# A change to a kernel

A Trainium2 kernel in raw Bass. Each change is traced through the code before it is run; then its result is given, and at the end why.

## The inputs

From the reference program:

~~~python
D_MODEL = 1024
BATCH = 1
SEQ = 512
DEPTH = 1
DEC_BATCH = 1
DEC_SEQ = 256
PAST_LEN = 128
A_HEADS = 4
A_HD = 64
A_VD = 2 * A_HD
A_ROT = A_HD // 4
A_THETA = 500000.0
Q_BLOCK = 128
R_HEADS = 4
R_DK = 64
R_DV = 2 * R_DK
R_CHUNK = 128
R_THETA = 10000.0
N_GROUPS = 4
EXPERTS_PER_GROUP = 8
N_EXPERTS = N_GROUPS * EXPERTS_PER_GROUP
TOP_K = 2
D_EXPERT = 512
EXPERT_BLOCK = 256
EPS = 1e-6
A_QK_W = A_HEADS * 2 * A_HD
A_V_W = A_HEADS * A_VD
R_QK_W = R_HEADS * R_DK
R_V_W = R_HEADS * R_DV
IN_WIDTHS = (A_QK_W, A_QK_W, A_V_W, R_QK_W, R_QK_W, R_V_W, R_V_W, D_MODEL, D_MODEL)
D_IN = sum(IN_WIDTHS)
kernel_name = 'hybrid_diffattn_retention_hmoe'
_drawn_inputs = setup_inputs
def setup_inputs(seed: int = 0) -> dict:
    key = jax.random.key(seed)
    ks = jax.random.split(key, 24)
    f32 = jnp.float32
    def nrm(k, shape, scale):
        return jax.random.normal(k, shape, f32) * scale
    base_decay = jnp.log(-jnp.log1p(-(2.0 ** (-5.0 - jnp.arange(R_HEADS, dtype=f32)))))
    return {
        'x_prompt': nrm(ks[0], (BATCH, SEQ, D_MODEL), 1.0),
        'x_sample': nrm(ks[1], (DEC_BATCH, DEC_SEQ, D_MODEL), 1.0),
        'attn_norm_g': 1.0 + nrm(ks[2], (DEPTH, D_MODEL), 0.02),
        'w_in': nrm(ks[3], (DEPTH, D_MODEL, D_IN), D_MODEL ** -0.5),
        'lam_q1': nrm(ks[4], (DEPTH, A_HD), 0.1),
        'lam_k1': nrm(ks[5], (DEPTH, A_HD), 0.1),
        'lam_q2': nrm(ks[6], (DEPTH, A_HD), 0.1),
        'lam_k2': nrm(ks[7], (DEPTH, A_HD), 0.1),
        'subln_g': 1.0 + nrm(ks[8], (DEPTH, A_VD), 0.02),
        'ret_decay_f': base_decay[None, :] + nrm(ks[9], (DEPTH, R_HEADS), 0.05),
        'ret_decay_b': base_decay[None, :] + nrm(ks[10], (DEPTH, R_HEADS), 0.05),
        'w_pa': nrm(ks[11], (DEPTH, A_V_W, D_MODEL), A_V_W ** -0.5),
        'w_pb': nrm(ks[12], (DEPTH, R_V_W, D_MODEL), R_V_W ** -0.5),
        'w_out': nrm(ks[13], (DEPTH, D_MODEL, D_MODEL), D_MODEL ** -0.5),
        'ffn_norm_g': 1.0 + nrm(ks[14], (DEPTH, D_MODEL), 0.02),
        'w_rg': nrm(ks[15], (DEPTH, D_MODEL, N_GROUPS), D_MODEL ** -0.5),
        'b_rg': nrm(ks[16], (DEPTH, N_GROUPS), 0.01),
        'w_re': nrm(ks[17], (DEPTH, N_GROUPS, D_MODEL, EXPERTS_PER_GROUP), D_MODEL ** -0.5),
        'b_re': nrm(ks[18], (DEPTH, N_GROUPS, EXPERTS_PER_GROUP), 0.01),
        'w1': nrm(ks[19], (DEPTH, N_EXPERTS, D_MODEL, D_EXPERT), D_MODEL ** -0.5),
        'w3': nrm(ks[20], (DEPTH, N_EXPERTS, D_MODEL, D_EXPERT), D_MODEL ** -0.5),
        'w2': nrm(ks[21], (DEPTH, N_EXPERTS, D_EXPERT, D_MODEL), D_EXPERT ** -0.5),
        'final_norm_g': 1.0 + nrm(ks[22], (D_MODEL,), 0.02),
    }
def setup_inputs(seed=0):
    import zlib
    import numpy as np
    out = dict(_drawn_inputs(seed))
    spreads = {}
    factors = {'subln_g': 2.948,
     'b_rg': 15.713,
     'b_re': 7.74,
     'final_norm_g': 22.544,
     'ffn_norm_g': 2.703}
    for name, (base, spread) in spreads.items():
        noise = np.random.default_rng([zlib.crc32(name.encode()), seed]).standard_normal(out[name].shape)
        drawn = base * np.exp(spread * noise) if base else spread * noise
        out[name] = jnp.asarray(drawn.astype(out[name].dtype))
    for name, factor in factors.items():
        out[name] = (out[name] * factor).astype(out[name].dtype)
    return out
~~~

## The kernel

This version passes the check below. Parts that the changes do not touch are left out, as marked.

~~~python
from contextlib import ExitStack
import concourse.bass as bass
from concourse import mybir
F32 = mybir.dt.float32
F32R = mybir.dt.float32r
I32 = mybir.dt.int32
U32 = mybir.dt.uint32
ALU = mybir.AluOpType
ACT = mybir.ActivationFunctionType
AX = mybir.AxisListType
P = 128
D = 1024
KC = D // P
SEQS = (512, 256)
T = sum(SEQS)
NT = T // P
H = 4
HD = 64
VD = 128
# ... lines 20 to 22 left out
NG, EPG = 4, 8
NE = NG * EPG
# ... lines 25 to 32 left out
KB = 1024
RELW = 7 * P
PIECE = 2048
RAWS = 6
HLS = 4
# ... lines 38 to 43 stand in the diff
                  ("cosR", 128), ("sinR", 128), ("e128", NE), ("grank", NG), ("erank", NE),
                  ("iota", P), ("thr", MAXB - 1), ("quart", 3), ("tok", NT)):
    _c[_name] = (_n, _n + _w)
    _n += _w
NCST = _n
def constants():
# ... lines 50 to 55 left out
    put("ident", np.eye(P))
# ... lines 57 to 75 left out
def hybrid_layer(nc, A):
    ctx = ExitStack()
    base = (nc.sbuf_base + 63) // 64 * 64
    RAW_O, HL_O, D_O, E_O = 0, 48 * KB, 112 * KB, 160 * KB
    def at(name, off, shape, dt=F32):
        return nc.alloc_sbuf_tensor_at(name, shape, dt, offset=base + off)
    raw = [at(f"raw{s}", RAW_O + s * 8 * KB, [P, PIECE]) for s in range(RAWS)]
    whi = [at(f"whi{s}", HL_O + s * 8 * KB, [P, PIECE], F32R) for s in range(HLS)]
    wlo = [at(f"wlo{s}", HL_O + (HLS + s) * 8 * KB, [P, PIECE], F32R) for s in range(HLS)]
    xTh = at("xTh", D_O, [P, KC, T], F32R)
    xTl = at("xTl", D_O + 24 * KB, [P, KC, T], F32R)
    oTh = [at(f"oTh{b}", D_O + b * 12 * KB, [P, H, T], F32R) for b in range(2)]
    oTl = [at(f"oTl{b}", D_O + (2 + b) * 12 * KB, [P, H, T], F32R) for b in range(2)]
# ... lines 89 to 104 left out
    rstd = small("rstd", [P, 32])
    rs_a = small("rs_a", [P, 32])
    gsub = small("gsub", [P, 1])
    lamv = small("lamv", [P, 4])
    decay = small("decay", [P, 8])
    mx = small("mx", [P, 2, 2])
# ... lines 111 to 123 left out
    F_O = off[0]
    FREE = 212800 - F_O
    assert FREE >= 36 * KB + 2400, FREE
    xin = at("xin", F_O, [P, NT, D])
    zst = [at(f"zst{s}", F_O + 24 * KB + s * 2 * KB, [P, 512]) for s in range(4)]
    junk = at("junk", F_O + 32 * KB, [P, D])
    rt_sq = at("rt_sq", F_O + 24 * KB, [P, D])
    zrow = at("zrow", F_O + 36 * KB, [P, 256])
    lamr = at("lamr", F_O + 36 * KB, [P, 4, HD])
    rt_v = at("rt_v", F_O + 32 * KB, [P, 4, 128])
    rt_p = at("rt_p", F_O + 36 * KB, [P, 4, 128])
    zqk = [at("zqk0", F_O, [P, 4, 1024]), at("zqk1", RAW_O, [P, 2, 1024])]
    zr = [at("zr0", F_O + 16 * KB, [P, 4, 512]), at("zr1", RAW_O + 8 * KB, [P, 2, 512])]
    zv = [at("zv0", HL_O + 24 * KB, [P, 4, 512]), at("zv1", RAW_O + 12 * KB, [P, 2, 512])]
    zvr = [at("zvr0", HL_O + 32 * KB, [P, 4, 512]), at("zvr1", RAW_O + 16 * KB, [P, 2, 512])]
    zgr = [at("zgr0", HL_O + 40 * KB, [P, 4, 512]), at("zgr1", RAW_O + 20 * KB, [P, 2, 512])]
    silu = [at("silu0", HL_O + 48 * KB, [P, 4, 512]), at("silu1", HL_O + 56 * KB, [P, 2, 512])]
    sqj = at("sqj", HL_O + 60 * KB, [P, 4, VD])
    qkT = at("qkT", HL_O, [P, 2, H, 512])
    rqkT = at("rqkT", HL_O + 16 * KB, [P, 2, 2, 512])
    wdec = at("wdec", RAW_O + 32 * KB, [P, H, RELW])
    prob = [at(f"prob{s}", F_O + s * 4 * KB, [P, 2, 512]) for s in range(2)]
# ... lines 146 to 153 stand in the diff
    xres = at("xres", F_O + 24 * KB, [P, D])
    g2 = at("g2", D_O + 40 * KB, [P, D])
    rT = at("rT", D_O + 44 * KB, [P, KC, P])
    rrow = [at(f"rrow{s}", F_O + (28 + 4 * s) * KB, [P, D]) for s in range(2)]
    wrt = at("wrt", F_O + 36 * KB, [P, KC, NG + NE])
    brt = at("brt", F_O + 36 * KB + 1280, [P, NG + NE])
    lg = at("lg", F_O + 36 * KB + 1536, [P, NT, NG + NE])
# ... lines 161 to 183 left out
    ehi = whi + [at(f"whi{s}", F_O + s % 4 * 8 * KB, [P, PIECE], F32R) for s in (4, 5)]
    elo = wlo + [at(f"wlo{s}", F_O + (2 + s % 4) * 8 * KB, [P, PIECE], F32R) for s in (4, 5)]
    ya = [[at(f"ya{t}{k}", RAW_O + (2 * t + k) * 4 * KB, [P, D]) for k in range(2)] for t in range(NT)]
# ... lines 187 to 189 left out
    ps = [ctx.enter_context(nc.psum_tensor(f"ps{i}", [P, 512], F32)) for i in range(8)]
# ... lines 191 to 193 left out
    ident = C("ident")
    z_d = nc.dram_tensor("z_scratch", [T, D_IN], F32, kind="Internal").ap()
    xn_d = nc.dram_tensor("xn_scratch", [T, D], F32, kind="Internal").ap()
    y_d = nc.dram_tensor("y_scratch", [NB * CAP, D], F32, kind="Internal").ap()
    def sem(name):
        return ctx.enter_context(nc.semaphore(name))
    with ctx:
# ... lines 201 to 204 left out
        s_raw = [sem(f"s_raw{s}") for s in range(RAWS)]
        s_hi = sem("s_hi")
        s_lo = sem("s_lo")
# ... lines 208 to 232 left out
        s_silu = sem("s_silu")
        s_rstd2 = sem("s_rstd2")
        s_ony = sem("s_ony")
        s_qT = sem("s_qT")
        s_qTc = sem("s_qTc")
        s_sc = sem("s_sc")
        s_mx = sem("s_mx")
        s_ex = sem("s_ex")
        s_a = sem("s_a")
        s_aT = sem("s_aT")
        s_aTc = sem("s_aTc")
        s_o = sem("s_o")
        s_oc = sem("s_oc")
        s_rs = sem("s_rs")
        s_rm = sem("s_rm")
        s_ry = sem("s_ry")
        s_ryc = sem("s_ryc")
        s_on = sem("s_on")
        s_oT = sem("s_oT")
        s_oTh = sem("s_oTh")
        s_oTl = sem("s_oTl")
        s_gl = [sem(f"s_gl{s}") for s in range(2)]
        s_gs = sem("s_gs")
# ... lines 256 to 309 left out
        w_pab = [A[n][0].rearrange("(h p) n -> p h n", p=P) for n in ("w_pa", "w_pb")]
        e_w = {"w1": A["w1"][0].rearrange("e (p c) f -> e p (c f)", c=KC),
               "w3": A["w3"][0].rearrange("e (p c) f -> e p (c f)", c=KC),
# ... lines 313 to 318 stand in the diff
            else:
                eng.wait_ge(s_lo, 5 * b + (PRE + j + (j == 0)))
        SEQ_T0 = (0, 4)
        SEQ_NT = (4, 2)
        ITS = [(s, h, qt) for s in range(2) for h in range(H) for qt in range(SEQ_NT[s])]
        def rotary(eng, link, v, half, cs, sn, tmp):
# ... lines 325 to 332 left out
            eng.tensor_tensor(x1, r[0], r[1], ALU.subtract)
            link(eng.tensor_tensor(x2_, r[2], r[3], ALU.add))
        @block.sync
        def _(sp):
# ... lines 337 to 340 left out
            sp.dma_start(gsub[:, :], A["subln_g"][0].rearrange("(p c) -> p c", c=1)).then_inc(s_par, 16)
# ... lines 342 to 347 left out
            def z_piece(i, j):
                c = bass.ds(i * 1024 + (j // 2) * 512, 512)
                sp.dma_start(raw[j][:, :].rearrange("p (c n) -> p c n", n=512),
# ... lines 351 to 353 left out
            def z_pieces(i):
                for j in range(4):
                    sp.wait_ge(s_lo, 4 * i + (j - 3))
# ... lines 357 to 359 left out
            def z_rows(s, dst, c0, n, done):
                t0, nt = SEQ_T0[s], SEQ_NT[s]
                rows = z_d[t0 * P:(t0 + nt) * P, :].rearrange("(t p) n -> p t n", p=P)
                sp.dma_start(dst[s][:, :, :], rows[:, :, c0:c0 + n]).then_inc(done[s], 16)
# ... lines 364 to 372 left out
            sp.wait_ge(s_lo, ZP)
# ... lines 374 to 378 left out
            def p_piece(p):
                slot = (3 + p) % RAWS
                dst = raw[slot][:, :].rearrange("p (c n) -> p c n", n=512)
                if p < 4:
                    src = w_pab[p % 2][:, :, (p // 2) * 512:(p // 2) * 512 + 512]
                else:
# ... lines 385 to 415 stand in the diff
            sp.dma_start(wrt[:, :, 0:NG], A["w_rg"][0].rearrange("(p c) g -> p c g", c=KC)).then_inc(s_rp, 16)
            for g in range(NG):
                sp.dma_start(wrt[:, :, NG + g * EPG:NG + (g + 1) * EPG],
# ... lines 419 to 428 left out
            def e_pieces(b, e):
                for j in range(6):
                    if not isinstance(b, int):
                        rest_done(sp, b - 1, j)
                    src = e_w[("w1", "w3", "w2")[j // 2]][bass.ds(e, 1), :, (j % 2) * PIECE:(j % 2 + 1) * PIECE]
                    sp.dma_start(raw[j][:, :], src[0]).then_inc(s_raw[j], 16)
            sp.wait_ge(s_lo, PRE)
# ... lines 436 to 451 left out
        def _(pe):
# ... lines 453 to 456 left out
            def input_columns(t):
                pe.wait_ge(s_xs, t + 1)
                for j in range(2):
# ... lines 460 to 462 left out
                    for c in range(4):
                        mm = pe.transpose(ps[4 + n % 4][:, c * P:(c + 1) * P],
                                          xin[:, t, 4 * j + c::KC], ident)
                    mm.then_inc(s_nT, 1)
# ... lines 467 to 469 left out
            def z_chunk(i, m):
                for t in range(NT):
# ... lines 472 to 480 left out
                    for j in range(2):
                        s = 2 * m + j
                        if t == 0:
                            pe.wait_ge(s_lo, 4 * i + (s + 1))
                        for k in range(4):
                            c = 4 * j + k
                            mm = split_mm(bank[:, :], xTh[:, c, t * P:(t + 1) * P], xTl[:, c, t * P:(t + 1) * P],
                                          whi[s][:, k * 512:(k + 1) * 512], wlo[s][:, k * 512:(k + 1) * 512],
                                          c == 0, c == KC - 1)
                        if t == NT - 1 and j == 0:
                            mm.then_inc(s_pe, 1)
                    mm.then_inc(s_zmm, 1)
# ... lines 493 to 497 left out
            def to_columns(s):
                for g in range(12):
# ... lines 500 to 502 left out
                    if g >= 2:
                        pe.wait_ge(s_qTc, G - 1)
                    for t in range(SEQ_NT[s]):
# ... lines 506 to 521 stand in the diff
                i1 = i0 + H * nt
                def scores(n):
                    _, h, qt = ITS[n]
                    if n >= 2:
# ... lines 526 to 532 stand in the diff
                    _, h, kt = ITS[n]
                    rows = slice((h % 2) * HD, (h % 2 + 1) * HD)
                    if n >= 1:
                        pe.wait_ge(s_rm, n)
                    pe.matmul(ps[6][:, 0:S], rqkT[rows, 1, h // 2, kt * P:(kt + 1) * P],
                              rqkT[rows, 0, h // 2, 0:S], start=True, stop=True).then_inc(s_rs, 1)
                def values(n):
                    _, h, qt = ITS[n]
                    pe.wait_ge(s_aTc, n + 1)
                    if n >= 1:
                        pe.wait_ge(s_oc, n)
                    for kt in range(nt):
                        mm = pe.matmul(ps[5][:, (n % 4) * VD:(n % 4 + 1) * VD],
                                       attT[n % 2][:, kt * P:(kt + 1) * P],
                                       zv[s][:, kt, h * VD:(h + 1) * VD], start=(kt == 0), stop=(kt == nt - 1))
                    mm.then_inc(s_o, 1)
                def ret_values(n):
                    _, h, kt = ITS[n]
                    pe.wait_ge(s_rm, n + 1)
                    if kt == 0 and 4 * s + h >= 1:
                        pe.wait_ge(s_ryc, 4 * s + h)
                    for qt in range(nt):
                        mm = pe.matmul(ps[7][:, qt * VD:(qt + 1) * VD], smk[n % 2][:, qt * P:(qt + 1) * P],
                                       zvr[s][:, kt, h * VD:(h + 1) * VD], start=(kt == 0 and qt == 0),
                                       stop=(kt == nt - 1 and qt == nt - 1), skip_group_check=True)
                    mm.then_inc(s_ry, 1)
# ... lines 559 to 561 left out
                scores(i0)
                for n in range(i0, i1):
# ... lines 564 to 566 left out
                    if n == i0:
                        pe.wait_ge(s_zlv[s], 16 * 3)
                    if n > i0:
                        values(n - 1)
                        ret_values(n - 1)
                    pe.wait_ge(s_a, n + 1)
                    if n >= 1:
                        pe.wait_ge(s_aTc, n)
# ... lines 575 to 580 stand in the diff
            attend(0, 0)
# ... lines 582 to 609 stand in the diff
                for j in range(2):
                    n = 2 * t + j
                    if n >= 2:
                        pe.wait_ge(s_mTl, n - 1)
                    for c in range(4):
                        mm = pe.transpose(ps[4 + n % 2][:, c * P:(c + 1) * P], mg[:, t, 4 * j + c::KC], ident)
                    mm.then_inc(s_mT, 1)
            def route_columns(t):
# ... lines 618 to 620 left out
                for j in range(2):
                    for c in range(4):
                        mm = pe.transpose(ps[j][:, c * P:(c + 1) * P], rrow[t % 2][:, 4 * j + c::KC], ident)
                    mm.then_inc(s_rTm, 1)
            def logits(t):
# ... lines 626 to 630 left out
                for c in range(KC):
                    mm = pe.matmul(ps[2][:, 0:NG + NE], rT[:, c, :], wrt[:, c, :],
                                   start=(c == 0), stop=(c == KC - 1))
                mm.then_inc(s_lg, 1)
            merged_to_columns(0)
            for t in range(NT):
# ... lines 637 to 639 left out
                for n in range(2):
                    if t >= 1:
                        pe.wait_ge(s_x2, 2 * t + n - 1)
                    for j in range(2):
                        p = 2 * n + j
                        if t == 0:
                            pe.wait_ge(s_lo, ZP + 4 + p + 1)
# ... lines 647 to 653 stand in the diff
                    mm.then_inc(s_w, 1)
                    if t >= 1 and n == 0:
                        route_columns(t - 1)
# ... lines 657 to 663 left out
            for u in range(1, NT + 1):
                mm = pe.matmul(ps[3][:, u * NE:(NT + 1) * NE], C("ones"), picked[:, 0:(NT + 1 - u) * NE],
                               start=False, stop=(u == NT), skip_group_check=True)
            mm.then_inc(s_rk, 1)
# ... lines 668 to 673 left out
            def x_to_columns(b, j):
                pe.wait_ge(s_gx, 16 * b + 16)
                for c in range(4):
                    mm = pe.transpose(ps[2 + j][:, c * P:(c + 1) * P], xg[:, 4 * j + c::KC], ident)
                mm.then_inc(s_eT, 1)
            def e_block(b, last):
                pe.wait_ge(s_eTl, 2 * b + 2)
                for m in range(2):
                    for j in range(2):
                        q = 2 * m + j
                        rest_done(pe, b, q)
                        for k in range(4):
                            c = 4 * j + k
                            mm = split_mm(ps[m][:, :], eTh[:, c, :], eTl[:, c, :],
                                          ehi[q][:, k * 512:(k + 1) * 512], elo[q][:, k * 512:(k + 1) * 512],
                                          c == 0, c == KC - 1)
                        if j == 0:
                            mm.then_inc(s_pe, 1)
                    mm.then_inc(s_h1, 1)
# ... lines 693 to 695 left out
                for c in range(4):
                    mm = pe.transpose(ps[4][:, c * P:(c + 1) * P], hh[:, c::4], ident)
                mm.then_inc(s_hT, 1)
# ... lines 699 to 702 left out
                for j in range(2):
# ... lines 704 to 712 left out
                    for k, n, w in parts:
                        c = 2 * j + k
                        mm = pe.matmul(ps[6 + n][:, :], hTl[:, c, :], ehi[q][:, w], start=False, stop=(c == 3))
                    if j == 0:
                        mm.then_inc(s_pe, 1)
                mm.then_inc(s_y, 1)
# ... lines 719 to 727 left out
        def _(act):
            def hi_piece(slot_raw, use, slot, freed=None):
                act.wait_ge(s_raw[slot_raw], 16 * use)
                if freed is not None:
                    act.wait_ge(*freed)
                act.activation(ehi[slot][:, :], raw[slot_raw][:, :], ACT.Copy).then_inc(s_hi, 1)
            act.wait_ge(s_lame, 1)
            act.activation(lamv[:, 2:4], lamv[:, 0:2], ACT.Exp).then_inc(s_lame, 1)
            act.activation(decay[:, :], decay[:, :], ACT.Exp).then_inc(s_decay, 1)
# ... lines 737 to 742 left out
            for t in range(NT):
                if t in (1, 3):
                    hi_piece(t // 2, 1, t // 2)
                act.mul(xin[:, t, :], xin[:, t, :], rstd[:, t:t + 1]).then_inc(s_xs, 1)
            for n in range(2 * NT):
                act.wait_ge(s_ntc, n + 1)
                act.activation(xTh[:, 4 * (n % 2):4 * (n % 2) + 4, (n // 2) * P:(n // 2 + 1) * P],
                               junk[:, (n % 2) * 512:(n % 2 + 1) * 512].rearrange("p (c k) -> p c k", k=P),
                               ACT.Copy).then_inc(s_nth, 1)
            def z_out(i, m, t):
# ... lines 753 to 757 left out
                act.activation(zst[k][:, :], ps[k][:, :], ACT.Copy).then_inc(s_zev, 1)
            def z_step(i, last=False):
                first = isinstance(i, int) and i == 0
                for m in range(2):
                    for t in range(NT):
                        z_out(i, m, t)
                        if t in (0, 2):
                            j = t // 2
                            if m == 0:
                                hi_piece(2 + j, i + 1, 2 + j,
                                         None if first else (s_zmm, 12 * i) if j else (s_pe, 2 * i))
                            elif not last:
                                hi_piece(j, i + 2, j, (s_zmm, 12 * i + 6) if j else (s_pe, 2 * i + 1))
# ... lines 771 to 774 left out
            act.activation(wdec[:, :, :], wdec[:, :, :], ACT.Exp).then_inc(s_wexp, 1)
            z_step(NCH // 2 - 1, last=True)
            act.wait_ge(s_gsub, 1)
            def columns_out(s):
                S = SEQ_NT[s] * P
                for g in range(12):
# ... lines 781 to 783 left out
                    dst = qkT[:, g // 4, g % 4, 0:S] if g < 8 else rqkT[:, (g - 8) // 2, g % 2, 0:S]
                    act.activation(dst, ps[4 + 2 * (g % 2)][:, 0:S], ACT.Copy).then_inc(s_qTc, 1)
            n_sq = [0]
            def square(src, col):
                q = n_sq[0]
                n_sq[0] += 1
                if q >= 4:
                    act.wait_ge(s_osq, q - 3)
                act.activation(sqj[:, q % 4, :], src, ACT.Square, accum_out=ssq[:, col:col + 1]).then_inc(s_osq, 1)
            def attend(s, i0):
                nt = SEQ_NT[s]
                S = nt * P
                i1 = i0 + H * nt
                def exps(n):
                    act.wait_ge(s_mx, n + 1)
# ... lines 799 to 816 stand in the diff
                        exps(n + 1)
                    if n == 2:
# ... lines 819 to 873 stand in the diff
                for j in range(2):
                    n = 2 * t + j
                    act.wait_ge(s_mT, n + 1)
                    if t >= 2:
                        act.wait_ge(s_w, 2 * (t - 1))
                    act.activation(mTh[t % 2][:, 4 * j:4 * j + 4, :].rearrange("p c k -> p (c k)"),
                                   ps[4 + n % 2][:, :], ACT.Copy).then_inc(s_mTh, 1)
            def route_copy(t):
                for j in range(2):
# ... lines 883 to 885 left out
                    act.activation(rT[:, 4 * j:4 * j + 4, :].rearrange("p c k -> p (c k)"),
                                   ps[j][:, :], ACT.Copy).then_inc(s_rTc, 1)
# ... lines 888 to 902 left out
            act.activation(gq[:, 1, :, :], gq[:, 0, :, :], ACT.Exp).then_inc(s_re, 1)
            act.activation(v6[:, 3, :], v6[:, 2, :], ACT.Exp).then_inc(s_re, 1)
            act.wait_ge(s_nb, 1)
            nb = act.value_load(nbi[0:1, 0:1], min_val=NE, max_val=NB)
            def x_hi(n, j):
                act.wait_ge(s_eT, n * 2 + (j + 1))
                act.activation(eTh[:, 4 * j:4 * j + 4, :].rearrange("p c k -> p (c k)"), ps[2 + j][:, :],
                               ACT.Copy).then_inc(s_eTh, 1)
# ... lines 911 to 914 left out
            def e_block(b, last):
# ... lines 916 to 926 left out
                act.activation(hTh[:, :, :].rearrange("p c k -> p (c k)"), ps[4][:, :], ACT.Copy).then_inc(s_hTh, 1)
# ... lines 928 to 934 left out
                for n in range(2):
                    act.activation(ystage[:, n * 512:(n + 1) * 512], ps[6 + n][:, :], ACT.Copy).then_inc(s_yc, 1)
# ... lines 937 to 950 left out
        def _(dve):
            n_link = [0]
            def link(ins):
# ... lines 954 to 962 stand in the diff
                link(dve.tensor_scalar(v, v, 1.0 / n_mean, EPS, ALU.mult, ALU.add))
                link(dve.tensor_scalar(a.bitcast(I32), v.bitcast(I32), 1, None, ALU.arith_shift_right))
                link(dve.tensor_scalar(y.bitcast(I32), a.bitcast(I32), -1.0, float(0x5f3759df), ALU.mult, ALU.add))
# ... lines 966 to 970 left out
            for k in range(2):
                link(dve.tensor_tensor_reduce(out=lamr[:, 2 * k, :], in0=lamr[:, 2 * k, :], in1=lamr[:, 2 * k + 1, :],
                                              scale=1.0, scalar=0.0, op0=ALU.mult, op1=ALU.add,
# ... lines 974 to 976 left out
            link(dve.tensor_tensor(lamv[:, 0:1], lamv[:, 3:4], lamv[:, 2:3], ALU.subtract))
            link(dve.tensor_scalar(lamv[:, 0:1], lamv[:, 0:1], -LAM_INIT, None, ALU.add))
            link(dve.tensor_scalar(gsub[:, :], gsub[:, :], 1.0 - LAM_INIT, None, ALU.mult))
# ... lines 980 to 982 left out
            for t in range(1, NT, 2):
                dve.wait_ge(s_x[t], 16)
                link(dve.tensor_tensor_reduce(out=rt_sq[:, :], in0=xin[:, t, :], in1=xin[:, t, :], scale=1.0, scalar=0.0,
# ... lines 986 to 989 left out
            for j in range(2):
                lo_piece(j, j, j + 1)
# ... lines 992 to 1002 left out
            for n in range(2 * NT):
# ... lines 1004 to 1006 left out
                sl = (slice(None), slice(4 * (n % 2), 4 * (n % 2) + 4), slice(n // 2 * P, (n // 2 + 1) * P))
                dve.tensor_tensor(xTl[sl], half_columns(n), xTh[sl].bitcast(F32), ALU.subtract).then_inc(s_ntl, 1)
            for j in range(2, 4):
                lo_piece(j, j, j + 1)
            def z_lo(i):
                for j in range(4):
                    lo_piece(j, j, 4 * i + (j + 1))
            for h in range(H):
# ... lines 1015 to 1030 left out
            def attend(s, i0):
                nt = SEQ_NT[s]
                S = nt * P
                i1 = i0 + H * nt
# ... lines 1035 to 1042 stand in the diff
                    dve.wait_ge(s_ex, n + 1)
                    if n >= 2:
                        dve.wait_ge(s_aT, n - 1)
                        dve.wait_ge(s_oc, n - 1)
# ... lines 1047 to 1049 left out
                    dve.scalar_tensor_tensor(out=att[n % 2][:, 0:S], in0=prob[n % 2][:, 1, 0:S],
                                             scalar=rc[:, n % 2, 1:2], in1=prob[n % 2][:, 0, 0:S],
                                             op0=ALU.mult, op1=ALU.add).then_inc(s_a, 1)
                def decayed(n):
                    _, h, kt = ITS[n]
                    dve.wait_ge(s_rs, n + 1)
                    if n >= 2:
                        dve.wait_ge(s_ry, n - 1)
                    dve.scalar_tensor_tensor(out=smk[n % 2][:, 0:S], in0=ps[6][:, 0:S], scalar=HD ** -0.5,
                                             in1=wdec[:, h, (3 - kt) * P:(3 - kt) * P + S],
                                             op0=ALU.mult, op1=ALU.mult).then_inc(s_rm, 1)
# ... lines 1061 to 1073 stand in the diff
                        maxes(n + 1)
# ... lines 1075 to 1119 stand in the diff
                dst = mg[:, k % NT, k // NT * 512:k // NT * 512 + 512]
                if b == 0:
                    dve.wait_ge(s_sgm, k + 1)
                dve.wait_ge(s_gs, n + 1)
                if b == 0:
                    dve.tensor_tensor(dst, ps[n % 4][:, :], g, ALU.mult).then_inc(s_pm, 1)
                else:
                    if k >= 2:
                        dve.wait_ge(s_mgd, k - 1)
# ... lines 1129 to 1139 stand in the diff
                    dve.wait_ge(s_mTh, n + 1)
                    dve.tensor_tensor(mTl[t % 2][:, 4 * j:4 * j + 4, :].rearrange("p c k -> p (c k)"),
                                      ps[4 + n % 2][:, :],
                                      mTh[t % 2][:, 4 * j:4 * j + 4, :].rearrange("p c k -> p (c k)").bitcast(F32),
                                      ALU.subtract).then_inc(s_mTl, 1)
# ... lines 1145 to 1148 left out
            for t in range(NT):
# ... lines 1150 to 1160 left out
                dve.scalar_tensor_tensor(out=rrow[t % 2][:, :], in0=x2[:, t, :], scalar=rstd[:, t:t + 1],
# ... lines 1162 to 1171 left out
            link(dve.tensor_reduce(v6[:, 0, :], grp, AX.X, ALU.max))
# ... lines 1173 to 1259 left out
            def x_lo(n, j):
                dve.wait_ge(s_eTh, n * 2 + (j + 1))
                dve.tensor_tensor(eTl[:, 4 * j:4 * j + 4, :].rearrange("p c k -> p (c k)"), ps[2 + j][:, :],
                                  eTh[:, 4 * j:4 * j + 4, :].rearrange("p c k -> p (c k)").bitcast(F32),
                                  ALU.subtract).then_inc(s_eTl, 1)
            def e_lo(b, j):
                lo_piece(j, j, 6 * b + (PRE + j + 1))
            def e_block(b, last):
# ... lines 1268 to 1276 left out
                dve.tensor_tensor(hTl[:, :, :].rearrange("p c k -> p (c k)"), ps[4][:, :],
                                  hTh[:, :, :].rearrange("p c k -> p (c k)").bitcast(F32),
                                  ALU.subtract).then_inc(s_hTl, 1)
# ... lines 1280 to 1284 left out
            dve.wait_ge(s_lo, PRE + 3)
# ... lines 1286 to 1312 left out
        def _(pool):
# ... lines 1314 to 1321 left out
            def link(ins):
                n_link[0] += 1
                ins.then_inc(s_pl, 1)
                pool.wait_ge(s_pl, n_link[0])
# ... lines 1326 to 1329 left out
            def silu_steps(s):
                pool.wait_ge(s_sg, s + 1)
                pool.tensor_tensor(silu[s][:, :, :], silu[s][:, :, :], zgr[s][:, :, :], ALU.mult).then_inc(s_silu, 1)
# ... lines 1333 to 1350 left out
            for j in range(4):
                pool.wait_ge(s_hi, PRE + j + 1)
                pool.tensor_tensor(elo[j][:, :], raw[j][:, :], ehi[j][:, :].bitcast(F32),
                                   ALU.subtract).then_inc(s_lo1 if j == 1 else s_lo, 1)
# ... lines 1355 to 1382 left out
            with pool.Fori(0, nb - 1) as b:
                pool.wait_ge(s_hi, 6 * b + (PRE + 8))
                pool.tensor_tensor(elo[1][:, :], raw[1][:, :], ehi[1][:, :].bitcast(F32),
                                   ALU.subtract).then_inc(s_lo1, 1)
# ... lines 1387 to 1418 left out
~~~

## The check

Each version is built for the chip and then run in the instruction-level simulator with its race detector on. The run must end, and the outputs must be finite and agree with the reference within bounds. A version can fail by a data race, a semaphore race, a deadlock, NaN or inf, wrong values, a read of memory that it has not written, or a refusal by the build. The simulator fills memory that was never written with NaN and refuses most reads of bytes that still belong to an earlier tile. The race detector takes semaphore waits and drains, with what follows from them, as order. Queue order serves between TensorE's matmuls and transposes, except in the row-tile case below; on another engine it does not order a compute instruction's write after an earlier compute instruction's read, whatever the distance. It also counts as data races, when nothing orders them, two engines on one PSUM bank and 32-partition quadrant, reads included; two matmuls from different row tiles of one tiling mode into one bank and quadrant; and two Pool instructions in which different Q7 cores both read or both write the same 16 partitions, the cores being counted from each operand's start partition. A wait on an engine's compute instruction covers its earlier compute instructions. Most reads of SBUF or PSUM bytes last written under another tensor's name are refused, padding included.

## Change 1, to the kernel above

~~~diff
--- before.py
+++ after.py
@@ -38,6 +38,8 @@
 ZP = 2 * NCH
 PP = 8
 PRE = ZP + PP
+P_HI = (3, 0, 1, 2)
+P_LO = (0, 1, 2, 3)
 _c = {}
 _n = 0
 for _name, _w in (("ident", P), ("tri", P), ("ones", P), ("rel", RELW), ("cosA", 32), ("sinA", 32),
@@ -146,8 +148,8 @@
     att = [at(f"att{s}", F_O + 8 * KB + s * 2 * KB, [P, 512]) for s in range(2)]
     attT = [at(f"attT{s}", F_O + 12 * KB + s * 2 * KB, [P, 512]) for s in range(2)]
     smk = [at(f"smk{s}", F_O + 16 * KB + s * 2 * KB, [P, 512]) for s in range(2)]
-    oun = at("oun", F_O + 20 * KB, [P, 4, 512])
-    yun = at("yun", F_O + 28 * KB, [P, 4, 512])
+    oun = [at("oun0", F_O + 20 * KB, [P, 4, 512]), at("oun1", RAW_O, [P, 2, 512])]
+    yun = [at("yun0", F_O + 28 * KB, [P, 4, 512]), at("yun1", RAW_O + 4 * KB, [P, 2, 512])]
     mg = at("mg", F_O, [P, NT, D])
     gat = [at(f"gat{s}", F_O + (24 + 4 * s) * KB, [P, 2, 512]) for s in range(2)]
     prd = [at(f"prd{s}", F_O + 32 * KB + s * 2 * KB, [P, 512]) for s in range(2)]
@@ -313,6 +315,7 @@
                "w2": A["w2"][0].rearrange("e (p c) n -> e p (c n)", c=4)}
         ZEROS = [(q, e, e + 8) for q in range(1, 4) for e in range(0, NE, 8)] + [(q, NE, NB) for q in range(4)]
         NZ = len(ZEROS)
+        O_BANK = ((2, 3), (5, 7))
         def rest_done(eng, b, j):
             if j == 1:
                 eng.wait_ge(s_lo1, b + 1)
@@ -385,31 +388,33 @@
                     q = p - 4
                     src = w_out[:, 4 * (q % 2):4 * (q % 2) + 4, (q // 2) * 512:(q // 2) * 512 + 512]
                 sp.dma_start(dst, src).then_inc(s_raw[slot], 16)
-            p_piece(0)
-            sp.wait_ge(s_rm, 24)
-            p_piece(1)
-            p_piece(2)
-            sp.wait_ge(s_ry, 24)
-            sp.wait_ge(s_o, 24)
-            sp.wait_ge(s_silu, 2)
-            for p in range(3, 6):
-                p_piece(p)
             def gate_half(k):
                 m, t = k // NT, k % NT
-                if k == 0:
-                    sp.wait_ge(s_oTl, 16)
                 if k >= 2:
                     sp.wait_ge(s_mgd, k - 1)
                 rows = z_d[t * P:(t + 1) * P, C_GA:C_GA + 2 * D].rearrange("p (b n) -> p b n", b=2)
                 sp.dma_start(gat[k % 2][:, :, :], rows[:, :, m * 512:(m + 1) * 512]).then_inc(s_gl[k % 2], 16)
+            p_piece(0)
             for k in range(4):
                 sp.wait_ge(s_zst[k], 16 * NCH * NT // 4)
-            for k in range(2 * NT):
+            sp.wait_ge(s_rm, 24)
+            p_piece(1)
+            p_piece(2)
+            sp.wait_ge(s_oTl, 8)
+            gate_half(0)
+            gate_half(1)
+            sp.wait_ge(s_ry, 24)
+            sp.wait_ge(s_o, 24)
+            sp.wait_ge(s_silu, 2)
+            p_piece(4)
+            p_piece(5)
+            sp.wait_ge(s_oT, 16)
+            p_piece(3)
+            for p in range(6, 8):
+                sp.wait_ge(s_lo, ZP + p - 5)
+                p_piece(p)
+            for k in range(2, 2 * NT):
                 gate_half(k)
-                if k == 1:
-                    for p in range(6, 8):
-                        sp.wait_ge(s_lo, ZP + p - 5)
-                        p_piece(p)
             sp.wait_ge(s_mgd, 2 * NT)
             sp.wait_ge(s_ys, 16 * NZ)
             sp.dma_start(g2[:, :], A["ffn_norm_g"].partition_broadcast(P)[:, 0, :]).then_inc(s_rp, 16)
@@ -506,16 +511,20 @@
                         src = zqk[s][:, t, g * P:(g + 1) * P] if g < 8 else zr[s][:, t, (g - 8) * P:(g - 7) * P]
                         mm = pe.transpose(ps[4 + 2 * (g % 2)][:, t * P:(t + 1) * P], src, ident)
                     mm.then_inc(s_qT, 1)
-            def outputs_to_columns(s, b):
-                for h in range(H):
-                    O = 8 * s + 4 * b + h
-                    pe.wait_ge((s_on, s_ony)[b], 4 * s + h + 1)
-                    if h >= 2 or b == 1:
-                        pe.wait_ge(s_oTl, O - 1)
-                    for t in range(SEQ_NT[s]):
-                        mm = pe.transpose(ps[5 + 2 * (h % 2)][:, t * P:(t + 1) * P],
-                                          (oun, yun)[b][:, t, h * VD:(h + 1) * VD], ident)
-                    mm.then_inc(s_oT, 1)
+            def outputs_to_columns(s, b, h):
+                O = 8 * s + 4 * b + h
+                pe.wait_ge((s_on, s_ony)[b], 4 * s + h + 1)
+                if O == 0:
+                    pe.wait_ge(s_ex, 16)
+                elif O == 8:
+                    pe.wait_ge(s_oc, 24)
+                    pe.wait_ge(s_ryc, 8)
+                elif O % 8 >= 2:
+                    pe.wait_ge(s_oTl, O - 1)
+                for t in range(SEQ_NT[s]):
+                    mm = pe.transpose(ps[O_BANK[s][h % 2]][:, t * P:(t + 1) * P],
+                                      (oun, yun)[b][s][:, t, h * VD:(h + 1) * VD], ident)
+                mm.then_inc(s_oT, 1)
             def attend(s, i0):
                 nt = SEQ_NT[s]
                 S = nt * P
@@ -526,7 +535,8 @@
                         pe.wait_ge(s_ex, n - 1)
                     for c in range(2):
                         rows = slice(c * HD, (c + 1) * HD)
-                        mm = pe.matmul(ps[2 * (n % 2) + c][:, 0:S], qkT[rows, 0, h, qt * P:(qt + 1) * P],
+                        out = ps[2 * (n % 2) + c][:, 0:S] if s == 0 else ps[n % 2][:, c * S:(c + 1) * S]
+                        mm = pe.matmul(out, qkT[rows, 0, h, qt * P:(qt + 1) * P],
                                        qkT[rows, 1, h, 0:S], start=True, stop=True)
                     mm.then_inc(s_sc, 1)
                 def ret_scores(n):
@@ -575,6 +585,8 @@
                     for kt in range(nt):
                         mm = pe.transpose(ps[4][:, kt * P:(kt + 1) * P], att[n % 2][:, kt * P:(kt + 1) * P], ident)
                     mm.then_inc(s_aT, 1)
+                    if s == 1:
+                        outputs_to_columns(0, (n - i0) // H, (n - i0) % H)
                 values(i1 - 1)
                 ret_values(i1 - 1)
             to_columns(0)
@@ -582,28 +594,25 @@
             pe.wait_ge(s_aTc, 16)
             pe.wait_ge(s_rm, 16)
             to_columns(1)
-            pe.wait_ge(s_oc, 16)
-            pe.wait_ge(s_ryc, 4)
-            outputs_to_columns(0, 0)
-            outputs_to_columns(0, 1)
+            attend(1, 16)
+            pe.wait_ge(s_oTh, 8)
             pe.wait_ge(s_oTl, 8)
-            attend(1, 16)
-            pe.wait_ge(s_oc, 24)
-            pe.wait_ge(s_ryc, 8)
-            outputs_to_columns(1, 0)
-            outputs_to_columns(1, 1)
-            pe.wait_ge(s_oTh, 16)
-            pe.wait_ge(s_oTl, 16)
             for n in range(4 * NT):
                 t, m = n % (2 * NT) // 2, n // (2 * NT) * 2 + n % 2
+                if n in (2, 4):
+                    for h in range(H):
+                        outputs_to_columns(1, n // 2 - 1, h)
+                if n == 8:
+                    pe.wait_ge(s_oTh, 16)
+                    pe.wait_ge(s_oTl, 16)
                 if n >= 4:
                     pe.wait_ge(s_pm, n - 3)
                 if t == 0:
                     pe.wait_ge(s_lo, ZP + m + 1)
                 for h in range(H):
                     mm = split_mm(ps[n % 4][:, :], oTh[m % 2][:, h, t * P:(t + 1) * P],
-                                  oTl[m % 2][:, h, t * P:(t + 1) * P], whi[m][:, h * 512:(h + 1) * 512],
-                                  wlo[m][:, h * 512:(h + 1) * 512], h == 0, h == H - 1)
+                                  oTl[m % 2][:, h, t * P:(t + 1) * P], whi[P_HI[m]][:, h * 512:(h + 1) * 512],
+                                  wlo[P_LO[m]][:, h * 512:(h + 1) * 512], h == 0, h == H - 1)
                 mm.then_inc(s_gs, 1)
             def merged_to_columns(t):
                 pe.wait_ge(s_mgd, NT + t + 1)
@@ -647,7 +656,8 @@
                         for k in range(4):
                             c = 4 * j + k
                             mm = split_mm(ps[6 + n][:, :], mTh[t % 2][:, c, :], mTl[t % 2][:, c, :],
-                                          whi[p][:, k * 512:(k + 1) * 512], wlo[p][:, k * 512:(k + 1) * 512],
+                                          whi[P_HI[p]][:, k * 512:(k + 1) * 512],
+                                          wlo[P_LO[p]][:, k * 512:(k + 1) * 512],
                                           c == 0, c == KC - 1)
                         if t == NT - 1 and j == 0:
                             mm.then_inc(s_pe, 1)
@@ -799,18 +809,19 @@
                     if n >= 2:
                         act.wait_ge(s_a, n - 1)
                     for c in range(2):
-                        e = act.activation(prob[n % 2][:, c, 0:S], ps[2 * (n % 2) + c][:, 0:S], ACT.Exp,
+                        src = ps[2 * (n % 2) + c][:, 0:S] if s == 0 else ps[n % 2][:, c * S:(c + 1) * S]
+                        e = act.activation(prob[n % 2][:, c, 0:S], src, ACT.Exp,
                                            bias=nm[:, n % 2, c:c + 1], scale=HD ** -0.5,
                                            accum_out=sume[:, n % 2, c:c + 1])
                     e.then_inc(s_ex, 1)
                 def squares(n):
                     _, h, qt = ITS[n]
                     act.wait_ge(s_oc, n + 1)
-                    square(oun[:, qt, h * VD:(h + 1) * VD], 4 * qt + h)
+                    square(oun[s][:, qt, h * VD:(h + 1) * VD], 4 * qt + h)
                     if qt == nt - 1:
                         act.wait_ge(s_ryc, 4 * s + h + 1)
                         for t in range(nt):
-                            square(yun[:, t, h * VD:(h + 1) * VD], 4 * nt + 4 * t + h)
+                            square(yun[s][:, t, h * VD:(h + 1) * VD], 4 * nt + 4 * t + h)
                 exps(i0)
                 for n in range(i0, i1):
                     if n + 1 < i1:
@@ -819,55 +830,67 @@
                         for q in range(2):
                             act.wait_ge(s_zlv[q], 16 * 3)
                             act.activation(silu[q][:, :, :], zgr[q][:, :, :], ACT.Sigmoid).then_inc(s_sg, 1)
+                    if s == 1 and n < i0 + H:
+                        normalise(0, n - i0)
+                    if n == i0 + 4 and s == 1:
+                        act.wait_ge(s_o, 16)
+                        act.wait_ge(s_ry, 16)
+                        hi_piece(3, 6, P_HI[0])
                     if n >= i0 + 2:
                         squares(n - 2)
                     act.wait_ge(s_aT, n + 1)
                     if n >= 2:
                         act.wait_ge(s_o, n - 1)
                     act.activation(attT[n % 2][:, 0:S], ps[4][:, 0:S], ACT.Copy).then_inc(s_aTc, 1)
+                    if s == 1 and n > i0:
+                        columns_hi(0, n - i0 - 1)
                 squares(i1 - 2)
                 squares(i1 - 1)
-            def normalise(s):
-                act.wait_ge(s_rstd2, s + 1)
+            def normalise(s, h):
+                if h == 0:
+                    act.wait_ge(s_rstd2, s + 1)
                 nt = SEQ_NT[s]
-                for h in range(H):
-                    for t in range(nt):
-                        v = oun[:, t, h * VD:(h + 1) * VD]
-                        o = act.mul(v, v, rstd[:, 4 * t + h:4 * t + h + 1])
-                    o.then_inc(s_on, 1)
-            def columns_hi(s, b):
-                for h in range(H):
-                    act.wait_ge(s_oT, 8 * s + 4 * b + h + 1)
-                    cols = slice(SEQ_T0[s] * P, (SEQ_T0[s] + SEQ_NT[s]) * P)
-                    act.activation(oTh[b][:, h, cols], ps[5 + 2 * (h % 2)][:, 0:SEQ_NT[s] * P], ACT.Copy,
-                                   scale=gsub[:, 0:1] if b == 0 else 1.0).then_inc(s_oTh, 1)
+                for t in range(nt):
+                    v = oun[s][:, t, h * VD:(h + 1) * VD]
+                    o = act.mul(v, v, rstd[:, 4 * t + h:4 * t + h + 1])
+                o.then_inc(s_on, 1)
+            def columns_hi(s, q):
+                b, h = q // H, q % H
+                act.wait_ge(s_oT, 8 * s + q + 1)
+                cols = slice(SEQ_T0[s] * P, (SEQ_T0[s] + SEQ_NT[s]) * P)
+                act.activation(oTh[b][:, h, cols], ps[O_BANK[s][h % 2]][:, 0:SEQ_NT[s] * P], ACT.Copy,
+                               scale=gsub[:, 0:1] if b == 0 else 1.0).then_inc(s_oTh, 1)
             columns_out(0)
             attend(0, 0)
             columns_out(1)
-            normalise(0)
-            columns_hi(0, 0)
-            columns_hi(0, 1)
             attend(1, 16)
-            normalise(1)
-            for p in range(2):
-                if p == 0:
-                    act.wait_ge(s_ry, 24)
-                    act.wait_ge(s_o, 24)
-                hi_piece((3 + p) % RAWS, [6, 1][p], p)
-            columns_hi(1, 0)
-            columns_hi(1, 1)
-            for p in range(2, 4):
-                hi_piece((3 + p) % RAWS, [1, 6][p - 2], p)
-            def out_hi(p):
-                hi_piece((3 + p) % RAWS, [6, 6, 7, 2][p - 4], p % 4, (s_gs, (p // 2 - 1) * 2 * NT - (p + 1) % 2))
-            for k in range(2 * NT):
+            columns_hi(0, 7)
+            def gate(k):
                 act.wait_ge(s_gl[k % 2], 16 * (k // 2 + 1))
                 act.activation(gat[k % 2][:, :, :], gat[k % 2][:, :, :], ACT.Sigmoid).then_inc(s_sgm, 1)
+            def merge_hi(p):
+                hi_piece((3 + p) % RAWS, (6, 1, 1, 6, 6, 6, 7, 2)[p], P_HI[p % 4],
+                         (s_gs, (p // 2 - 1) * 2 * NT - (p + 1) % 2) if p >= 4 else None)
+            act.wait_ge(s_o, 24)
+            act.wait_ge(s_ry, 24)
+            merge_hi(1)
+            for h in range(H):
+                normalise(1, h)
+            merge_hi(2)
+            gate(0)
+            gate(1)
+            for q in range(2 * H):
+                columns_hi(1, q)
+            gate(2)
+            gate(3)
+            merge_hi(3)
+            for k in range(4, 2 * NT):
+                gate(k)
                 if k == NT + 1:
-                    out_hi(4)
-                    out_hi(5)
-            out_hi(6)
-            out_hi(7)
+                    merge_hi(4)
+                    merge_hi(5)
+            merge_hi(6)
+            merge_hi(7)
             def e_hi0(j):
                 hi_piece(j, (7, 7, 7, 8, 3, 2)[j], j)
             def merged_hi(t):
@@ -954,9 +977,10 @@
                 n_link[0] += 1
                 ins.then_inc(s_dv, 1)
                 dve.wait_ge(s_dv, n_link[0])
-            def lo_piece(slot_raw, slot, q):
+            def lo_piece(slot_raw, slot, q, slot_hi=None):
                 dve.wait_ge(s_hi, q)
-                dve.tensor_tensor(elo[slot][:, :], raw[slot_raw][:, :], ehi[slot][:, :].bitcast(F32),
+                hi = ehi[slot if slot_hi is None else slot_hi]
+                dve.tensor_tensor(elo[slot][:, :], raw[slot_raw][:, :], hi[:, :].bitcast(F32),
                                   ALU.subtract).then_inc(s_lo, 1)
             def rsqrt(c0, c1, n_mean, link):
                 v, y, a = ssq[:, c0:c1], rstd[:, c0:c1], rs_a[:, c0:c1]
@@ -1035,8 +1059,12 @@
                 def maxes(n):
                     b = 2 * (n % 2)
                     dve.wait_ge(s_sc, n + 1)
-                    dve.tensor_reduce(mx[:, n % 2, 0:1], ps[b][:, 0:S], AX.X, ALU.max)
-                    link(dve.tensor_reduce(mx[:, n % 2, 1:2], ps[b + 1][:, 0:S], AX.X, ALU.max))
+                    if s == 0:
+                        dve.tensor_reduce(mx[:, n % 2, 0:1], ps[b][:, 0:S], AX.X, ALU.max)
+                        link(dve.tensor_reduce(mx[:, n % 2, 1:2], ps[b + 1][:, 0:S], AX.X, ALU.max))
+                    else:
+                        link(dve.tensor_reduce(mx[:, n % 2, :], ps[n % 2][:, 0:2 * S].rearrange("p (c k) -> p c k", c=2),
+                                               AX.X, ALU.max))
                     dve.tensor_scalar(nm[:, n % 2, :], mx[:, n % 2, :], -HD ** -0.5, None,
                                       ALU.mult).then_inc(s_mx, 1)
                 def weights(n):
@@ -1061,13 +1089,15 @@
                 def outputs(n):
                     _, h, qt = ITS[n]
                     dve.wait_ge(s_o, n + 1)
-                    dve.tensor_scalar(oun[:, qt, h * VD:(h + 1) * VD], ps[5][:, (n % 4) * VD:(n % 4 + 1) * VD],
+                    dve.tensor_scalar(oun[s][:, qt, h * VD:(h + 1) * VD], ps[5][:, (n % 4) * VD:(n % 4 + 1) * VD],
                                       rc[:, n % 2, 0:1], None, ALU.mult).then_inc(s_oc, 1)
                     if qt == nt - 1:
                         dve.wait_ge(s_ry, n + 1)
-                        dve.tensor_copy(yun[:, 0:nt, h * VD:(h + 1) * VD],
+                        dve.tensor_copy(yun[s][:, 0:nt, h * VD:(h + 1) * VD],
                                         ps[7][:, 0:S].rearrange("p (t v) -> p t v", v=VD)).then_inc(s_ryc, 1)
                 maxes(i0)
+                if s == 1:
+                    norms(0)
                 for n in range(i0, i1):
                     weights(n)
                     if n + 1 < i1:
@@ -1075,45 +1105,52 @@
                     decayed(n)
                     if n > i0:
                         outputs(n - 1)
+                    if s == 1:
+                        if n < i0 + H:
+                            normalise(0, n - i0)
+                        if n == i0 + 4:
+                            merge_lo(0)
+                        if n > i0:
+                            columns_lo(0, n - i0 - 1)
                 outputs(i1 - 1)
-            def normalise(s):
-                nt = SEQ_NT[s]
-                w = 8 * nt
+            def norms(s):
+                w = 8 * SEQ_NT[s]
                 dve.wait_ge(s_osq, w if s == 0 else 32 + w)
                 rsqrt(0, w, VD, link)
                 dve.sem_inc(s_rstd2, 1)
-                dve.wait_ge(s_silu, s + 1)
-                for h in range(H):
-                    for t in range(nt):
-                        v = yun[:, t, h * VD:(h + 1) * VD]
-                        o = dve.scalar_tensor_tensor(out=v, in0=v, scalar=rstd[:, 4 * nt + 4 * t + h:4 * nt + 4 * t + h + 1],
-                                                     in1=silu[s][:, t, h * VD:(h + 1) * VD],
-                                                     op0=ALU.mult, op1=ALU.mult)
-                    o.then_inc(s_ony, 1)
-            def columns_lo(s, b):
-                for h in range(H):
-                    O = 8 * s + 4 * b + h
-                    dve.wait_ge(s_oTh, O + 1)
-                    cols = slice(SEQ_T0[s] * P, (SEQ_T0[s] + SEQ_NT[s]) * P)
-                    dve.scalar_tensor_tensor(out=oTl[b][:, h, cols], in0=ps[5 + 2 * (h % 2)][:, 0:SEQ_NT[s] * P],
-                                             scalar=gsub[:, 0:1] if b == 0 else 1.0,
-                                             in1=oTh[b][:, h, cols].bitcast(F32),
-                                             op0=ALU.mult, op1=ALU.subtract).then_inc(s_oTl, 1)
+            def normalise(s, h):
+                nt = SEQ_NT[s]
+                if h == 0:
+                    dve.wait_ge(s_silu, s + 1)
+                for t in range(nt):
+                    v = yun[s][:, t, h * VD:(h + 1) * VD]
+                    col = 4 * nt + 4 * t + h
+                    o = dve.scalar_tensor_tensor(out=v, in0=v, scalar=rstd[:, col:col + 1],
+                                                 in1=silu[s][:, t, h * VD:(h + 1) * VD],
+                                                 op0=ALU.mult, op1=ALU.mult)
+                o.then_inc(s_ony, 1)
+            def columns_lo(s, q):
+                b, h = q // H, q % H
+                dve.wait_ge(s_oTh, 8 * s + q + 1)
+                cols = slice(SEQ_T0[s] * P, (SEQ_T0[s] + SEQ_NT[s]) * P)
+                dve.scalar_tensor_tensor(out=oTl[b][:, h, cols], in0=ps[O_BANK[s][h % 2]][:, 0:SEQ_NT[s] * P],
+                                         scalar=gsub[:, 0:1] if b == 0 else 1.0,
+                                         in1=oTh[b][:, h, cols].bitcast(F32),
+                                         op0=ALU.mult, op1=ALU.subtract).then_inc(s_oTl, 1)
+            def merge_lo(p):
+                lo_piece((3 + p) % RAWS, P_LO[p % 4], ZP + p + 1, P_HI[p % 4])
             dve.wait_ge(s_wexp, 1)
             for k in range(4):
                 dve.wait_ge(s_zst[k], 16 * NCH * NT // 4)
             attend(0, 0)
-            normalise(0)
-            columns_lo(0, 0)
-            columns_lo(0, 1)
             attend(1, 16)
-            normalise(1)
-            for p in range(2):
-                lo_piece((3 + p) % RAWS, p, ZP + p + 1)
-            columns_lo(1, 0)
-            columns_lo(1, 1)
-            for p in range(2, 4):
-                lo_piece((3 + p) % RAWS, p, ZP + p + 1)
+            columns_lo(0, 7)
+            dve.wait_ge(s_ony, H)
+            dve.wait_ge(s_on, H)
+            norms(1)
+            merge_lo(1)
+            for h in range(H):
+                normalise(1, h)
             for n in range(4 * NT):
                 k, b = n // 2, n % 2
                 g = gat[k % 2][:, b, :]
@@ -1129,11 +1166,18 @@
                     dve.tensor_tensor(prd[k % 2][:, :], ps[n % 4][:, :], g, ALU.mult).then_inc(s_pm, 1)
                     dve.wait_ge(s_pm, n + 1)
                     dve.tensor_tensor(dst, dst, prd[k % 2][:, :], ALU.add).then_inc(s_mgd, 1)
+                if n == 1:
+                    merge_lo(2)
+                if n in (1, 3):
+                    for h in range(H):
+                        columns_lo(1, n // 2 * H + h)
+                if n == 5:
+                    merge_lo(3)
                 if n == 2 * NT + 5:
-                    for p in range(4, 6):
-                        lo_piece((3 + p) % RAWS, p % 4, ZP + p + 1)
-            for p in range(6, 8):
-                lo_piece((3 + p) % RAWS, p % 4, ZP + p + 1)
+                    merge_lo(4)
+                    merge_lo(5)
+            merge_lo(6)
+            merge_lo(7)
             def merged_lo(t):
                 for j in range(2):
                     n = 2 * t + j
~~~

### Trace

1. The hunks in order.
 - Constants: `P_HI = (3, 0, 1, 2)` and `P_LO = (0, 1, 2, 3)` give merge pieces separate hi and lo slots.
 - `oun`, `yun` become pairs. The s=1 members lie at RAW_O and RAW_O+4 KB.
 - `O_BANK = ((2, 3), (5, 7))` names the banks for output transposes.
 - Sync queue: gate halves 0 and 1 move earlier, behind `s_oTl` 8; p_piece(3) waits `s_oT` 16; pieces 6 and 7 precede the gate loop.
 - PE: `outputs_to_columns(s, b, h)` takes one head and is called inside attend(1) and at n = 2, 4 of the merge loop.
 - PE scores, s=1: both components go into `ps[n % 2]` at columns c*S.
 - ACT: exps reads the new layout; normalise, columns_hi and merge_hi are interleaved.
 - DVE: maxes does one reduce for s=1; norms, normalise, columns_lo and merge_lo are interleaved.

2. Buffers oun1 and yun1 occupy RAW_O 0..8 KB, the bytes of zqk1 and raw0. Are the to_columns(1) reads of zqk1 finished before outputs(16) writes oun1? DVE waits `s_o` 17, and that matmul follows to_columns(1) on PE, where completion is in order. Ordered. The load of raw0 is `sp.wait_ge(s_oT, 16)` then `p_piece(3)`; all transposes out of oun1/yun1 are done, and those waited on `s_on` and `s_ony`. Ordered too.

3. Other loads. p1 and p2 fill raw4/raw5 over wdec after `s_rm` 24. p4 fills raw1 over zr1/zv1 after `s_o` 24. p5 fills raw2 over zvr1/zgr1 after `s_ry` 24 and `s_silu` 2. gate_half(0), (1) fill F_O+24..32 KB over oun0/yun0 after `s_oTl` 8, when items 0..7 have been transposed. The z_scratch stores are covered by the `s_zst` waits. No overlap remains open.

4. Merge slots. Piece 0 uses whi3 (HL_O+24 KB, zv0) and wlo0 (zvr0). At n = 20 ACT waits `s_o` 16 and `s_ry` 16, the last s=0 readers, and `merge_lo(0)` follows through `s_hi`. Piece 1 uses whi0 (qkT), behind `s_o` 24, and wlo1 (zgr0), already consumed before `s_silu`. Piece 2's wlo2 is silu0, read by DVE itself in normalise(0). Queue order would not serve, but `dve.wait_ge(s_ony, H)` does. Piece 3's wlo3 covers silu1 and sqj; columns_lo(1, 7) came first, and its chain through `s_oTh`, `s_oT` and `s_ony` covers the reads. The raw use counts (6,1,1,6,6,6,7,2) keep the old values per slot.

5. PE scores, the hunk that changes banks. Take n = 16, S = 256:
`out = ps[2 * (n % 2) + c][:, 0:S] if s == 0 else ps[n % 2][:, c * S:(c + 1) * S]`
`rows = slice(c * HD, (c + 1) * HD)`.
 - c = 0: operands qkT[0:64], row tile starting at 0, output ps[0] columns 0..255, all 128 output partitions.
 - c = 1: operands qkT[64:128], row tile starting at 64, output ps[0] columns 256..511, all 128 output partitions.
 Both contract over 64 rows and write all 128 output partitions, so both are in one tiling mode. For s = 0 they went to ps[0] and ps[1], or ps[2] and ps[3].

6. Does anything order those two matmuls? The only wait is before the c loop, on `s_ex`; inside it there is none, and the increment sits after both (`mm.then_inc(s_sc, 1)`). Queue order is not enough across row tiles. The Trainium skill's PSUM page says that different row tiles may not access one PSUM bank at the same time, that software must synchronise them, and that on trn2 such writes into one bank and quadrant raise a collision error. Disjoint columns do not rescue the pair, since the hazard is per bank and quadrant. All four quadrants are shared here. This follows to a data race at scores(16), and again at every n up to 23.

7. Is the neighbouring ret_scores similar? It alternates row tiles by h into ps[6], but waits `s_rm` n first, which covers the previous matmul. That place stays ordered.

8. Reuse of banks around scores. scores(16) into ps[0] waits `s_ex` 15, covering exps(14); scores(17) into ps[1] waits `s_ex` 16. The transposes to ps[2]/ps[3] begin with `pe.wait_ge(s_ex, 16)`, so exps(15), and the maxes before it, have left those banks. Items 2 to 7 wait `s_oTl` O-1, the release of item O-2 in the same bank. For s = 1, item 8 waits `s_oc` 24 and `s_ryc` 8 for ps[5] and ps[7].

9. The maxes view has shape [P, 2, 256], reduced on X to [P, 2], matching `mx[:, n % 2, :]`. The second start=True clears written bits of the bank but not data, so component 0's finished values remain. Finite results would follow if no collision were counted.

10. Could a cycle stop it before scores(16)? Nothing earlier changed: attend(0) keeps its order, and norms(0) needs `s_osq` 32 from squares at its end. Middle trip n = 18: PE item 2 needs `s_on` 3 (ACT's trip 18, before its `s_aT` wait) and `s_oTl` 1 (DVE's trip 17). Last trip n = 23: item 7 needs `s_ony` 4 and `s_oTl` 6, given on DVE's trip 22. ACT's columns_hi(0, 6) at n = 23 needs `s_oT` 7 from trip 22. No loop closes.

11. rstd and ssq reuse: ACT passes `s_rstd2` 1 before squares(16) overwrites ssq; norms(1) follows `s_ony` 4 and `s_on` 4, so readers of rstd have finished. The merge loop also moves: PE n = 2 supplies items 8..11, where item 10 needs columns_lo(1, 0), run after DVE's n = 1. At n = 4 the output transposes precede PE's `s_pm` wait, so DVE's n = 3 can finish.

12. The buffer moves and waits hold where the lines are printed. The one open fault is certain on every schedule: two unsynchronised matmuls from row tiles 0 and 64 into one bank and the same quadrants, first at n = 16. The forecast is a data race reported on PSUM bank 0 in the second sequence's scores.

Verdict before the run: it fails with a data race (chance of passing: 4 in 100).

### Result

The version failed with a data race.

~~~text
PsumBankConflict: PSUM bank conflict (core 0): PE WRITE(ps0) and the earlier PE WRITE(ps0) both use PSUM bank 0, partitions 0-31, and nothing orders them: the earlier instruction is PE instruction #1801 and engine PE is only synchronized with PE instructions through #1800. PSUM collision: two Tensor Engine matmuls from different row tiles (stationary operands at SBUF partitions 0 and 64, tiling mode 64x128) write the same PSUM bank quadrant (partitions 0-127 and 0-127) without ordering. The PE array runs different row tiles of one tiling mode concurrently; on trn2 this is NRT error 1004 (PSUM_COLLISION) at 4 or more fp32 columns per matmul and silently wrong sums at 1-2 columns.
Prior Instruction I-1650 :  PE Matmult wait:S[s_ex]>=15 out=[dt.float32@ps0_set:[[512, 128], [1, 256]]] in=[dt.float32@qkT_120_set+2048:[[4096, 64], [1, 256]], dt.float32@qkT_120_set:[[4096, 64], [1, 128]]] start_tensor_calc=True stop_tensor_calc=True tile_size=(64, 128) tile_position=(0, 0) 
Current Instruction I-1651 :  PE Matmult out=[dt.float32@ps0_set+256:[[512, 128], [1, 256]]] in=[dt.float32@qkT_120_set+264192:[[4096, 64], [1, 256]], dt.float32@qkT_120_set+262144:[[4096, 64], [1, 128]]] start_tensor_calc=True stop_tensor_calc=True tile_size=(64, 128) tile_position=(64, 0)  update:S[s_sc]++1
~~~

## Trying a fix

Steps 5 and 6 found it: instructions I-1650 (c = 0, tile_position (0, 0)) and I-1651 (c = 1, tile_position (64, 0)) are scores(16), both on ps0, 256 columns apart. The repair must order them by a completed semaphore; separate banks are not free, as banks 2 and 3 now serve the transposes.

~~~diff
--- before.py
+++ after.py
@@ -239,4 +239,5 @@
         s_qTc = sem("s_qTc")
         s_sc = sem("s_sc")
+        s_sc0 = sem("s_sc0")
         s_mx = sem("s_mx")
         s_ex = sem("s_ex")
@@ -539,4 +540,7 @@
                         mm = pe.matmul(out, qkT[rows, 0, h, qt * P:(qt + 1) * P],
                                        qkT[rows, 1, h, 0:S], start=True, stop=True)
+                        if s == 1 and c == 0:
+                            mm.then_inc(s_sc0, 1)
+                            pe.wait_ge(s_sc0, n - i0 + 1)
                     mm.then_inc(s_sc, 1)
                 def ret_scores(n):
~~~

For n = 16 to 23 the wait counts 1 to 8, so c = 1 starts only after c = 0 has completed; s_sc still rises once per item. The wait depends only on an earlier PE matmul and closes no cycle. One more semaphore is taken. The remaining risk is a fault hidden behind this one, most likely where left-out expert code reuses whi slots that P_HI has rotated, or a semaphore total that cannot be seen. Chance of passing: 80 in 100.

The patched version passed the check.

The run confirms the cure in the check; the patched version was not run on a chip. `s_sc0` gives up the overlap of the two row tiles. "The repair must order them" and "separate banks are not free" are false: component c could use `ps[c]` at columns (n % 2) * S, with `scores(n)` waiting for `s_ex` n. The forecast's risk in the expert code rested on left-out lines. `ret_scores` already waits on `s_rm`.

## Why change 1 failed

The deciding rule is in the Trainium skill's PSUM page: matmuls from different row tiles may not write one bank and quadrant at the same time, and software must keep them apart. Before the change, `ps[2 * (n % 2) + c]` gave each component its own bank. A chip would be harmed: the page measures error 1004 at four or more fp32 columns per matmul, and here there are 256. This kernel was not run on a chip.

The trace in hindsight. The forecast was right. Steps 5 and 6 decided it, and the message bears both out.

One false detail, in step 10: "needs `s_ony` 4 and `s_oTl` 6, given on DVE's trip 22". Of the two, `s_oTl` 6 comes from trip 22, through `columns_lo(0, 5)`. `s_ony` 4 comes from `normalise(0, 3)` on trip 19. The finding of no cycle stands.

The patched version keeps the moved buffers, slots and waits of steps 2 to 4, 8, 10 and 11, and it passed, so this check found no second fault in them.

To carry over. When matmul outputs are packed into fewer PSUM banks, compare the stationary operands' start partitions: two matmuls from different row tiles of one tiling mode that write one bank and quadrant need the first one's completion ordered before the second, even on disjoint columns and one queue.
